# A change to a kernel

A Trainium2 kernel in raw Bass. Each change is traced through the code before it is run; then its result is given, and at the end why.

## The inputs

From the reference program:

~~~python
D_MODEL = 1024
BATCH = 1
SEQ = 512
DEPTH = 2
N_EVEN = (DEPTH + 1) // 2
N_ODD = DEPTH // 2
NORM_EPS = 1e-6
SSD_HEAD_DIM = 64
SSD_HEADS = 16
SSD_GROUPS = 2
SSD_HEADS_PER_GROUP = SSD_HEADS // SSD_GROUPS
SSD_STATE = 128
SSD_CHUNK = 128
CONV_WIDTH = 4
D_SSM = SSD_HEADS * SSD_HEAD_DIM
CONV_DIM = D_SSM + 2 * SSD_GROUPS * SSD_STATE
GLA_HEADS = 4
GLA_KEY_DIM = D_MODEL // 2
GLA_VAL_DIM = D_MODEL
GLA_HEAD_K = GLA_KEY_DIM // GLA_HEADS
GLA_HEAD_V = GLA_VAL_DIM // GLA_HEADS
GLA_GATE_RANK = 16
GLA_GATE_NORM = 16.0
GLA_CHUNK = 64
IN_SIZES = (D_SSM, CONV_DIM, SSD_HEADS, GLA_KEY_DIM, GLA_KEY_DIM, GLA_VAL_DIM, GLA_VAL_DIM, GLA_GATE_RANK)
IN_COLS = sum(IN_SIZES)
MIX_WIDTH = D_SSM + GLA_VAL_DIM
MLA_HEADS = 16
MLA_NOPE = 64
MLA_ROPE = 32
MLA_V = 64
MLA_Q_RANK = 384
MLA_KV_RANK = 256
ROPE_THETA = 10000.0
ATTN_BLOCK = 128
FFN_HIDDEN = -(-(8 * D_MODEL) // (3 * 256)) * 256
DEPTH_2 = 1
HG_HEADS = 8
HG_DK = 128
HG_DV = 128
HG_CHUNK = 64
RET_HEADS = 4
def setup_inputs(seed=0):
    out = dict(first_inputs(seed))
    for name, value in second_inputs(seed + 1).items():
        if name != "x":
            out[name + "_2"] = value
    return out
def setup_inputs(seed=0):
    import zlib
    import numpy as np
    out = dict(_drawn_inputs(seed))
    spreads = {}
    factors = {'ssd_norm': 2.933,
     'gla_norm': 3.985,
     'mix_norm_odd': 5.926,
     'q_lora_norm': 8.0,
     'kv_lora_norm': 6.973,
     'q_nope_norm': 8.0,
     'q_rope_norm': 8.0,
     'k_nope_norm': 8.0,
     'k_rope_norm': 8.0,
     'norm_mix_w_2': 3.226,
     'hg_norm_w_2': 24.043,
     'norm_ffn_w_2': 27.424,
     'final_norm_w_2': 7.752}
    for name, (base, spread) in spreads.items():
        noise = np.random.default_rng([zlib.crc32(name.encode()), seed]).standard_normal(out[name].shape)
        drawn = base * np.exp(spread * noise) if base else spread * noise
        out[name] = jnp.asarray(drawn.astype(out[name].dtype))
    for name, factor in factors.items():
        out[name] = (out[name] * factor).astype(out[name].dtype)
    return out
~~~

## The kernel

This version passes the check below. Parts that the changes do not touch are left out, as marked.

~~~python
import math
from contextlib import ExitStack, nullcontext
import numpy as np
import concourse.bass as bass
from concourse import mybir
F32 = mybir.dt.float32
F32R = mybir.dt.float32r
I32 = mybir.dt.int32
U32 = mybir.dt.uint32
ALU = mybir.AluOpType
ACT = mybir.ActivationFunctionType
AX = mybir.AxisListType
P = 128
# ... lines 14 to 34 left out
        self.tally, self.engine, self.n = tally, engine, 0
# ... lines 36 to 41 left out
def const_table():
# ... lines 43 to 45 left out
    out = {"ident": eye, "ones": np.ones((P, P), f), "tri": (s[:, None] <= s[None, :]).astype(f)}
# ... lines 47 to 101 left out
class Core:
    def __init__(self, nc, ctx, dram):
# ... lines 104 to 112 left out
        self.basic = self.sb(ctx, "basic", [P, 3 * P])
# ... lines 114 to 116 left out
        self.ident = self.basic[:, 0:P]
        self.ones = self.basic[:, P:2 * P]
        self.tri = self.basic[:, 2 * P:3 * P]
        self.ps = ctx.enter_context(nc.psum_tensor("ps", [P, 8, T], F32))
# ... lines 121 to 183 left out
def start(c, block, x_dram, then, weight, sq):
    at = CONST_AT["ident"][0]
# ... lines 186 to 189 left out
    def _(sp):
# ... lines 191 to 193 left out
        for k in range(1, DT):
# ... lines 195 to 197 left out
            if k == 1:
                sp.dma_start(c.basic[:], c.dram["consts"][:, at:at + 3 * P]).then_inc(basic_loaded.sem, 16)
# ... lines 200 to 240 left out
def occupy(c, pe, bank, n):
    for _ in range(n):
        pe.matmul(c.ps[:, bank, 0:3 * P], c.ident, c.basic[:, 0:3 * P], start=True, stop=True)
# ... lines 244 to 254 left out
class Input:
# ... lines 256 to 297 left out
    def turn(self, pe):
        c = self.c
        pe.wait_ge(c.rstd_done.sem, c.rstd_done.at(1))
        for j in range(NCH):
            mm = pe.transpose(c.ps[:, RS, j * P:(j + 1) * P], c.r[:, j * P:(j + 1) * P], c.ident)
# ... lines 303 to 852 left out
CARRY = NCH - 1
OFF = [0, 512, 896, 1152]
WID = 1280
class StateSpace:
# ... lines 857 to 967 left out
    def tensor(self, pe, i):
        c = self.c
        if i == 1:
            pe.wait_ge(self.acum_made.sem, self.acum_made.at(1))
            for x, rows in enumerate((self.dt, self.acum)):
                for j in range(NCH):
                    at = x * P + j * 32
                    mm = pe.transpose(c.ps[:, 2, at:at + NH], rows[:, j * P:(j + 1) * P], c.ident[0:NH, 0:NH])
            mm.then_inc(self.acum_turned.sem, 1)
def ssd(c, z, xbc, state, then):
# ... lines 978 to 981 left out
    with ExitStack() as ctx:
# ... lines 983 to 985 left out
        Bt = c.sb(ctx, "b_rows", [P, NG, CARRY, P])
        S = c.sb(ctx, "state", [P, NG, CARRY, T])
# ... lines 988 to 995 left out
        with nc.Block() as block:
# ... lines 997 to 1003 left out
            def _(pe):
# ... lines 1005 to 1013 left out
                for g in range(NG):
                    for j in range(CARRY):
                        mm = pe.transpose(c.ps[:, 2 + g, j * P:(j + 1) * P], Bf(g, j), c.ident)
                    mm.then_inc(b_turned.sem, 1)
                for n in range(8):
# ... lines 1019 to 1021 left out
                    for q in range(4):
                        mm = pe.transpose(c.ps[:, 4 + n % 2, q * P:(q + 1) * P], xs(4 * f + q)[:, j * P:(j + 1) * P], c.ident)
                    mm.then_inc(x_turned.sem, 1)
                for n in range(2 * CARRY):
                    g, j = n // CARRY, n % CARRY
# ... lines 1027 to 1033 left out
                for k in range(DT):
# ... lines 1035 to 1053 left out
                    if k % 4 == 0:
                        pe.wait_ge(s_made.sem, s_made.at(CARRY * (g + 1)))
# ... lines 1056 to 1064 left out
            def _(act):
                for g in range(NG):
                    act.wait_ge(b_turned.sem, b_turned.at(g + 1))
                    act.copy(Bt[:, g, :, :], c.ps[:, 2 + g, 0:CARRY * P].rearrange("p (j n) -> p j n", j=CARRY)
# ... lines 1069 to 1090 left out
            def _(pool):
                pool.sem_inc(c.lo_done.sem, 2)
                for n in range(2 * CARRY):
                    g, j = n // CARRY, n % CARRY
# ... lines 1095 to 1107 left out
            def _(dve):
# ... lines 1109 to 1125 left out
                def states(n):
                    g, j = n // CARRY, n % CARRY
# ... lines 1128 to 1153 left out
                    keep_x(n)
                    weights(0, n)
                for n in range(4, 8):
                    keep_x(n)
                    if n > 4:
                        states(n - 5)
                for j in range(4):
                    weights(1, j)
                    if j < 3:
                        states(CARRY + j)
                pair(0)
                for k in range(1, DT):
                    pair(k)
                    join(k - 1)
                join(DT - 1)
                dve.wait_ge(added.sem, added.at(DT))
    c.started = (2, 1)
    c.spend(NG, cb_made, cb_kept, b_turned, b_kept, y_summed, y_log, y_rstd)
    c.spend(DT, y_squared)
    c.spend(2 * CARRY, left_made, s_summed, s_made)
    c.spend(2 * CARRY - NG, s_decayed)
    c.spend(DT, x_turned, x_kept, weights_made, inside, outside, carried_in, skipped, added, gated, z_made)
    state.close()
def silu_steps(c, x, n):
    return [lambda act, k=k: act.activation(x[:, k, :], x[:, k, :], ACT.Silu).then_inc(c.g_ready.sem, 1)
            for k in range(n)] + [lambda act: act.wait_ge(c.g_ready.sem, c.g_ready.at(n))]
def log_and_exp(act):
    act.preload_act_table_set(LOG_AND_EXP)
def scaled(c, x, n, factor):
    def program(dve):
        dve.tensor_scalar(x[:, 0:n, :], x[:, 0:n, :], factor, None, ALU.mult).then_inc(c.h_ready.sem, 1)
        dve.wait_ge(c.h_ready.sem, c.h_ready.at(1))
    return program
def forget_attention(c, q, k, F, v, out, gate, masks, masks_loaded, then):
    nc = c.nc
    H, LV, MASKED = 8, 7, 5
    BASE = (2, 6, 4)
    with ExitStack() as ctx:
        A = c.sb(ctx, "scores", [P, 4, T])
        G = c.sb(ctx, "gate_products", [P, 2, T])
        dec = c.sb(ctx, "chunk_decay", [P, H, NCH])
        kendT = c.sb(ctx, "kendT", [P, 2, CARRY * P])
        S = c.sb(ctx, "S", [P, 2, CARRY, P])
        sq = c.sb(ctx, "sq", [P, 2, T])
        tally = c.tally
        zeroed, diag_done, q_made, level_done, region_done = (
            tally("zeroed"), tally("diag_done"), tally("q_made"), tally("level_done"), tally("region_done"))
        moved, grown, kept, base_kept = tally("moved"), tally("grown"), tally("kept"), tally("base_kept")
        turned, turn_kept, s_summed, s_made = tally("turned"), tally("turn_kept"), tally("s_summed"), tally("s_made")
        summed, o_squared, o_free, o_summed, o_log, o_rstd, gated = (
            tally("summed"), tally("o_squared"), tally("o_free"), tally("o_summed"), tally("o_log"), tally("o_rstd"),
            tally("gated"))
        def level(h, l):
            return 2 * MASKED * (h // 2) + 2 * l + h % 2 + 1
        def region(h, l):
            return 4 * (h // 2) + 2 * (l - MASKED) + h % 2 + 1
        def move(h, l):
            return 2 * (2 * LV * (h // 2) + 2 * (l - 1) + h % 2 + 1)
        def growth(h, l):
            return 2 * LV * (h // 2) + 2 * (l - 1) + h % 2 + 1
        def products(h, w):
            if w == 1:
                return F(h)
            if w == P:
                return dec[:, h, :]
            at = T - 2 * T // w
            return G[:, h % 2, at:at + T // w]
        def cut(t, j):
            return t[:, j * P:(j + 1) * P]
        with nc.Block() as block:
            @block.sync
            def _(sp):
                for s, piece in enumerate(then):
                    sp.dma_start(c.ring[:, s * SLOT:s * SLOT + D], piece
                                 ).then_inc((c.slot0_loaded, c.slot1_loaded)[s].sem, 16)
            @block.tensor
            def _(pe):
                def diagonal(h):
                    if h >= 3:
                        pe.wait_ge(base_kept.sem, base_kept.at(h - 2))
# ... lines 1234 to 1241 stand in the diff
                        pe.wait_ge(moved.sem, moved.at(move(h, l)))
                    if l < MASKED:
                        n = level(h, l) - 1
                        if n >= 2:
                            pe.wait_ge(kept.sem, kept.at(n - 1))
                        for j in range(NCH):
                            mm = pe.matmul(cut(c.ps[:, n % 2, :], j), cut(k(h), j), cut(q(h), j), start=True, stop=True)
                        mm.then_inc(level_done.sem, 1)
                        return
                    for b in range(T // (2 * w)):
                        left, right = slice(2 * w * b, 2 * w * b + w), slice(2 * w * b + w, 2 * w * (b + 1))
                        rows = slice(2 * w * b % P, 2 * w * b % P + w)
                        mm = pe.matmul(c.ps[rows, BASE[h % 3], right], k(h)[:, left], q(h)[:, right], start=True, stop=True)
                    mm.then_inc(region_done.sem, 1)
                def turn(h):
                    pe.wait_ge(moved.sem, moved.at(move(h, LV)))
                    if h:
                        pe.wait_ge(turn_kept.sem, turn_kept.at(h))
                    for j in range(CARRY):
                        mm = pe.transpose(cut(c.ps[:, 3, :], j), cut(k(h), j), c.ident)
                    mm.then_inc(turned.sem, 1)
                def states(h):
                    pe.wait_ge(turn_kept.sem, turn_kept.at(h + 1))
                    if h >= 2:
                        pe.wait_ge(o_log.sem, o_log.at(h // 2 * 2))
                    if h % 2:
                        pe.wait_ge(s_made.sem, s_made.at(CARRY * h))
                    for j in range(CARRY):
                        mm = pe.matmul(cut(c.ps[:, 7, :], j), cut(kendT[:, h % 2, :], j), cut(v(j), h), start=True, stop=True)
                    mm.then_inc(s_summed.sem, 1)
                def outputs(h):
                    pe.wait_ge(base_kept.sem, base_kept.at(h + 1))
                    pe.wait_ge(s_made.sem, s_made.at(CARRY * (h + 1)))
                    if h:
                        pe.wait_ge(o_free.sem, o_free.at(h))
                    for j in range(NCH):
                        o = cut(c.ps[:, 5, :], j)
                        mm = pe.matmul(o, cut(v(j), h), cut(A[:, h % 4, :], j), start=True, stop=j == 0)
                        if j:
                            mm = pe.matmul(o, S[:, h % 2, j - 1, :], cut(q(h), j), start=False, stop=True)
                    mm.then_inc(summed.sem, 1)
                def sum_squares(h):
                    if h:
                        pe.wait_ge(o_log.sem, o_log.at(h))
                    pe.wait_ge(o_squared.sem, o_squared.at(h + 1))
                    pe.matmul(c.ps[:, 7, :], c.ones, sq[:, h % 2, :], start=True, stop=True).then_inc(o_summed.sem, 1)
                diagonal(0)
                diagonal(1)
                for a in range(0, H, 2):
                    for l in range(LV):
                        scores(a, l)
                        scores(a + 1, l)
                        if l == LV - 1 and a + 2 < H:
                            diagonal(a + 2)
                            diagonal(a + 3)
                        if a and l == 0:
                            turn(a - 2)
                            turn(a - 1)
                        if a and l in (1, 2):
                            states(a + l - 3)
                        if a and l in (3, 4):
                            outputs(a + l - 5)
                        if a and l in (5, 6):
                            sum_squares(a + l - 7)
                turn(H - 2)
                turn(H - 1)
                states(H - 2)
                states(H - 1)
                outputs(H - 2)
                outputs(H - 1)
                sum_squares(H - 2)
                sum_squares(H - 1)
            @block.scalar
            def _(act):
                def keep_turn(h):
                    act.wait_ge(turned.sem, turned.at(h + 1))
                    if h >= 2:
                        act.wait_ge(s_summed.sem, s_summed.at(h - 1))
                    act.copy(kendT[:, h % 2, :], c.ps[:, 3, 0:CARRY * P]).then_inc(turn_kept.sem, 1)
                def outputs(h):
# ... lines 1322 to 1342 left out
            def _(dve):
# ... lines 1344 to 1377 left out
                def masked(h, l, bank):
                    return dve.copy_predicated(A[:, h % 4, :].rearrange("p (n t) -> p n t", t=P),
                                               cut(masks, l).unsqueeze(1).broadcast_to([P, NCH, P]),
                                               c.ps[:, bank, :].rearrange("p (n t) -> p n t", t=P))
                def states(h):
# ... lines 1383 to 1385 left out
                    for j in range(CARRY):
                        n = CARRY * h + j
                        bank = cut(c.ps[:, 7, :], j)
# ... lines 1389 to 1408 left out
                dve.wait_ge(s_made.sem, s_made.at(CARRY * H))
# ... lines 1410 to 1427 left out
    c.spend(CARRY * H, s_made)
# ... lines 1429 to 1512 left out
def direct_attention(c, x, v, out, gate, then):
    nc = c.nc
    H, W = 4, 2 * P
    with ExitStack() as ctx:
        kendT = c.sb(ctx, "kendT", [P, 2, T])
        S = c.sb(ctx, "S", [P, 2, 3, W])
# ... lines 1519 to 1524 left out
        with nc.Block() as block:
# ... lines 1526 to 1531 left out
            def _(pe):
                def cut(t, j):
                    return t[:, j * P:(j + 1) * P]
# ... lines 1535 to 1545 left out
                def turn(h):
                    if h:
                        pe.wait_ge(turn_kept.sem, turn_kept.at(h))
                    for j in range(CARRY):
                        mm = pe.transpose(cut(c.ps[:, 2, :], j), cut(x.kend(h), j), c.ident)
                    mm.then_inc(turned.sem, 1)
                def states(h):
                    pe.wait_ge(turn_kept.sem, turn_kept.at(h + 1))
                    for j in range(CARRY):
                        n = CARRY * h + j
                        if n >= 2:
                            pe.wait_ge(s_made.sem, s_made.at(n - 1))
                        pe.matmul(c.ps[:, 3 + n % 2, 0:W], cut(kendT[:, h % 2, :], j), v(j)[:, h * W:(h + 1) * W],
                                  start=True, stop=True).then_inc(s_summed.sem, 1)
                def outputs(h):
                    pe.wait_ge(kept.sem, kept.at(2 * h + 2))
                    pe.wait_ge(s_made.sem, s_made.at(CARRY * (h + 1)))
                    if h:
                        pe.wait_ge(o_free.sem, o_free.at(2 * h))
                    for y in range(2):
                        for j in range(NCH):
                            o = cut(c.ps[:, 5 + y, :], j)
                            mm = pe.matmul(o, v(j)[:, h * W + y * P:h * W + (y + 1) * P], cut(x.A[:, h % 2, :], j),
                                           start=True, stop=j == 0)
                            if j:
                                mm = pe.matmul(o, S[:, h % 2, j - 1, y * P:(y + 1) * P], cut(x.qbegin(h), j),
# ... lines 1572 to 1593 left out
            def _(act):
                def keep_turn(h):
                    act.wait_ge(turned.sem, turned.at(h + 1))
                    if h >= 2:
                        act.wait_ge(s_summed.sem, s_summed.at(CARRY * (h - 1)))
                    act.copy(kendT[:, h % 2, 0:CARRY * P], c.ps[:, 2, 0:CARRY * P]).then_inc(turn_kept.sem, 1)
# ... lines 1600 to 1628 left out
            def _(dve):
# ... lines 1630 to 1640 left out
                def states(h):
                    for j in range(CARRY):
                        n = CARRY * h + j
# ... lines 1644 to 1658 left out
                dve.wait_ge(s_made.sem, s_made.at(CARRY * H))
# ... lines 1660 to 1672 left out
    c.spend(CARRY * H, s_summed, s_made)
# ... lines 1674 to 1956 left out
def latent_attention(c, then, q, oq, x_in, run):
# ... lines 1958 to 1965 left out
    with ExitStack() as ctx:
# ... lines 1967 to 2002 left out
        with nullcontext(run) as block:
# ... lines 2004 to 2047 left out
            def _(pe):
# ... lines 2049 to 2129 left out
                def turn(n):
# ... lines 2131 to 2138 left out
                    for j in range(i + 1):
                        mm = pe.transpose(c.ps[:, 3 + n % 2, j * P:(j + 1) * P], probs[n % 3][:, j * P:(j + 1) * P], c.ident)
# ... lines 2141 to 2150 left out
                def turn_out(k):
# ... lines 2152 to 2154 left out
                    for i in range(NCH):
                        mm = pe.transpose(c.ps[:, 7, i * P:(i + 1) * P], heads_out[k % 2][:, i, :], c.ident)
# ... lines 2157 to 2847 left out
def peer_stream(c, hh, hl, out):
    nc, d = c.nc, c.dram
    w = d["w_peer_q"]
    with ExitStack() as ctx:
# ... lines 2852 to 2929 left out
        with nc.Block() as block:
# ... lines 2931 to 3185 left out
            def _(pe):
# ... lines 3187 to 3210 left out
                def turn_x(g):
# ... lines 3212 to 3214 left out
                    for k in range(4):
                        mm = pe.transpose(c.ps[:, 4 + g % 2, k * P:(k + 1) * P], c.xT[:, half * 4 + k, t * P:(t + 1) * P],
                                          c.ident)
# ... lines 3218 to 3259 left out
                for x in range(3):
                    for t in range(1, NCH):
                        mm = pe.transpose(c.ps[:, 2 + x, (t - 1) * P:t * P], chosen[:, t, x, :], c.ident)
# ... lines 3263 to 3306 left out
            def _(dve):
                ch = Chain(c.dve_chain, dve)
                dve.sem_inc(weight_lo_done.sem, 4)
                dve.tensor_copy(identR[:], c.ident).then_inc(ident_made.sem, 1)
# ... lines 3311 to 3573 left out
~~~

## The check

Each version is built for the chip and then run in the instruction-level simulator with its race detector on. The run must end, and the outputs must be finite and agree with the reference within bounds. A version can fail by a data race, a semaphore race, a deadlock, NaN or inf, wrong values, a read of memory that it has not written, or a refusal by the build. The simulator fills memory that was never written with NaN and refuses most reads of bytes that still belong to an earlier tile. The race detector takes semaphore waits and drains, with what follows from them, as order. Queue order serves between TensorE's matmuls and transposes, except in the row-tile case below; on another engine it does not order a compute instruction's write after an earlier compute instruction's read, whatever the distance. It also counts as data races, when nothing orders them, two engines on one PSUM bank and 32-partition quadrant, reads included; two matmuls from different row tiles of one tiling mode into one bank and quadrant; and two Pool instructions in which different Q7 cores both read or both write the same 16 partitions, the cores being counted from each operand's start partition. A wait on an engine's compute instruction covers its earlier compute instructions. Most reads of SBUF or PSUM bytes last written under another tensor's name are refused, padding included.

## Change 1, to the kernel above

~~~diff
--- before.py
+++ after.py
@@ -1234,8 +1234,13 @@
                     for j in range(NCH):
                         mm = pe.matmul(cut(c.ps[:, BASE[h % 3], :], j), cut(k(h), j), cut(q(h), j), start=True, stop=True)
                     mm.then_inc(diag_done.sem, 1)
+                def idle():
+                    for _ in range(2):
+                        pe.matmul(cut(c.ps[:, 3, :], CARRY), c.ident, c.basic[:, 0:P], start=True, stop=True)
                 def scores(h, l):
                     w = 2 ** l
+                    if l >= 3 or l and h < 2:
+                        idle()
                     if l == 0:
                         pe.wait_ge(q_made.sem, q_made.at(h + 1))
                     else:
~~~

### Trace

1. The diff has one hunk, in the TensorE program of `forget_attention`. It adds `idle()`, two matmuls with output `cut(c.ps[:, 3, :], CARRY)`. With `CARRY = NCH - 1` and four chunks, that is bank 3, columns 384 to 511, all 128 partitions. Stationary operand: `c.ident`. Moving operand: `c.basic[:, 0:P]`. `scores(h, l)` gains a call under `l >= 3 or l and h < 2`. No semaphore, pool tag or tile is added.

2. Operands. `c.ident` is `self.basic[:, 0:P]`, so both operands are the same [128, 128] SBUF slice with contraction 128. The output is 128 fp32 columns, inside one 2 KiB bank. `occupy` issues the same form with 384 columns. The slice is filled by the `basic_loaded` DMA in `start`, and `basic` belongs to `Core`. The existing `turn` reads the same identity. `idle` is defined before `scores`, and `cut`, `CARRY` and `P` are all in scope. Legal and written.

3. When does it run? `and` binds tighter than `or`. For a=0 (h=0,1): l=0 gives no call, and l=1 to 6 call it. For a=2, 4, 6: l=0, 1, 2 give no call, and l=3 to 6 call it. `diagonal`, `turn`, `states`, `outputs` and `sum_squares` never call it.

4. Which other code touches bank 3 in this function? TensorE's `turn(h)` writes columns 0 to 383, and ScalarE's `act.copy(kendT[:, h % 2, :], c.ps[:, 3, 0:CARRY * P])` reads them. Levels use banks 0 and 1, `BASE` gives 2, 6, 4, outputs use 5, states and square sums use 7. DVE's `masked` takes a `bank` whose calls are left out; its matching TensorE products lie in banks 0, 1 and `BASE`. The hazard to test is thus an idle matmul beside `keep_turn`. Disjoint columns do not help: the Trainium skill's PSUM page says that collisions go by bank and quadrant, reads included.

5. Trip a=0. Idle matmuls run at l=1 to 6, and no `turn` has been issued, since `if a and l == 0` is false. The first `turned` increment lies later in the same queue, so `keep_turn(0)` starts only after `turned.at(1)`, which also covers the earlier TensorE writes. No overlap inside the block.

6. Trip a=2. At l=0, after the scores, `turn(0)` is issued; `turn(1)` waits `turn_kept.at(1)`. ScalarE may now be copying for h=1. Scores at l=1 carry no idle; then `states(0)` waits `turn_kept.at(1)`. Scores at l=2 carry no idle; then `states(a + l - 3)` = `states(1)` runs `pe.wait_ge(turn_kept.sem, turn_kept.at(h + 1))` with value 2. Both copies carry their increment, so bank 3 has no reader left. Only then comes `scores(2, 3)` with the first idle. The guard `l >= 3` falls exactly after that wait.

7. Trip a=4: `turn(2)` and `turn(3)` at l=0, `states(3)` waits `turn_kept.at(4)` after the l=2 scores, idle from l=3. Trip a=6: `turn(4)` and `turn(5)`, `states(5)` waits `turn_kept.at(6)`, idle at l=3 to 6. Afterwards `turn(H - 2)` and `turn(H - 1)` follow with no further idle, so the copies for h=6 and 7 meet no new write.

8. Data and bits. Does `start=True` harm an accumulation? It clears bits over bank 3 only. The accumulating group in `outputs` is in bank 5 and is closed within its call. Bank 3 otherwise holds transposes, each ended by ScalarE's copy before the next idle. Columns 384 to 511 are read by no printed line, since the copy stops at 384. The region matmuls write row slices of `BASE` banks from contraction over all 128 partitions, so no row tiles of different position share bank 3.

9. Deadlock? `idle` waits on nothing and increments nothing. The counts in `level`, `region` and `move` are unaffected, and each `then_inc` still hangs on its own `mm`, which `idle` does not rebind.

10. Entry from the preceding phase. The first idle is after `scores(0, 0)`, with its `q_made.at(1)` wait, earlier than the first old use of bank 3. Could an earlier phase's reader of bank 3 still be running? The function opens its own `nc.Block()`, and `diagonal(0)` already writes bank 2 with no printed wait at its start for h=0. The preceding phase's lines are left out, so this is not settled beyond that.

11. Weighing: no certain fault appears. The riskiest access is the idle write at `scores(2, 3)` against `keep_turn(1)`, closed by `turn_kept.at(2)` in `states(1)`. A residual doubt is the earlier entry into bank 3 at a=0. The forecast is that the version passes.

Verdict before the run: it passes the check (chance of passing: 90 in 100).

### Result

The version passed the check.

## Why change 1 passed

A near version failed with a data race:

~~~text
PsumBankConflict: PSUM bank conflict (core 0): Activation READ(ps) and the earlier PE WRITE(ps) both use PSUM bank 3, partitions 0-31, and nothing orders them: the earlier instruction is PE instruction #6874 and engine Activation is only synchronized with PE instructions through #6866.
Prior Instruction I-10264 :  PE Matmult out=[dt.float32@ps_set+1920:[[4096, 128], [1, 128]]] in=[dt.float32@basic_8_set:[[384, 128], [1, 128]], dt.float32@basic_8_set:[[384, 128], [1, 128]]] start_tensor_calc=True stop_tensor_calc=True tile_size=(128, 128) tile_position=(0, 0) 
[cut]
~~~

From that version to this one:

~~~diff
--- before.py
+++ after.py
@@ -1240,5 +1240,5 @@
                 def scores(h, l):
                     w = 2 ** l
-                    if l:
+                    if l >= 3 or l and h < 2:
                         idle()
                     if l == 0:
~~~

The tightest place is the first `idle()` after a pair of turns. `idle` writes bank 3, columns 384 to 511. ScalarE's `keep_turn` reads columns 0 to 383 of the same bank, and disjoint columns give no protection: by the Trainium skill's PSUM page, collisions go by bank and quadrant, reads included.

For a=2, `turn(0)` and `turn(1)` follow the l=0 scores. Only `states(1)`, after the l=2 scores, runs `pe.wait_ge(turn_kept.sem, turn_kept.at(h + 1))` with value 2, which shows that both copies are done. The guard `if l >= 3 or l and h < 2:` puts the next idle just after that wait. The same holds for a=4 (value 4) and a=6 (value 6). Heads 0 and 1 may idle from l=1, because no turn has been issued yet.

The near version had `if l:`, so `scores(2, 1)` idled straight after `turn(1)`. Its message names a bank 3 write at offset 1920, which is 3 × 512 + 384, the idle output, against an Activation read. The read is likely `keep_turn`'s copy; the message does not name the head.

On a chip. No chip run of this version is shown, and a pass in the simulator leaves that open.

The trace in hindsight. The forecast was right. Steps 6 and 7 decided it: they place `turn_kept.at(2)`, `at(4)` and `at(6)` ahead of the idles at l=3, and step 5 covers heads 0 and 1. Step 10 rested on left-out lines and left open an earlier phase's use of bank 3 at entry; the passing run settles that doubt for the simulator only. Step 4 left DVE's `bank` arguments unseen; the pass reports no conflict there either.

To carry over. When dummy matmuls are added to a PSUM bank that another engine evacuates, check for each trip that the queue has already waited on the last evacuation's semaphore, even if the columns are disjoint.
